# A change to a kernel

A Trainium2 kernel in raw Bass. Each change is traced through the code before it is run; then its result is given, and at the end why.

## The inputs

From the reference program:

~~~python
D_MODEL = 1024
BATCH = 1
SEQ = 256
DEPTH = 1
DEC_BATCH = 8
DEC_SEQ = 4
PAST_LEN = 2048
PAGE_SIZE = 128
ML_H = 4
ML_DK = 128
ML_DV = 128
ML_W = ML_H * ML_DV
MLSTM_CHUNK = 64
GD_H = 4
GD_DK = 128
GD_DV = 128
GD_W = GD_H * GD_DV
GD_CONV_CH = 2 * GD_H * GD_DK + GD_W
CONV_W = 4
GDN_CHUNK = 64
XA_H = 4
XA_DH = 128
XA_W = XA_H * XA_DH
MEM_LEN = 256
N_GROUPS = 4
EXPERTS_PER_GROUP = 4
N_EXPERTS = N_GROUPS * EXPERTS_PER_GROUP
TOP_K_IN_GROUP = 2
D_EXPERT = 512
EPS = 1e-6
IN_SIZES = (ML_H * ML_DK, ML_H * ML_DK, ML_W, ML_H, ML_H, ML_W,
            GD_CONV_CH, GD_H, GD_H, GD_W,
            XA_W,
            D_MODEL, D_MODEL, D_MODEL)
N_IN = sum(IN_SIZES)
kernel_name = 'hybrid_mlstm_gdn_memxattn_hmoe_step'
~~~

The reference program's inputs, by name, type and shape:

~~~text
x_prompt: float32 [1, 256, 1024]
x_sample: float32 [8, 4, 1024]
mem_prompt: float32 [1, 256, 1024]
cache_mem_k: float32 [1, 8, 256, 4, 128]
cache_mem_v: float32 [1, 8, 256, 4, 128]
state_mlstm_C: float32 [1, 8, 4, 128, 128]
state_mlstm_n: float32 [1, 8, 4, 128]
state_mlstm_m: float32 [1, 8, 4]
state_gdn_S: float32 [1, 8, 4, 128, 128]
state_gdn_conv: float32 [1, 8, 3, 1536]
norm_mix: float32 [1, 1024]
w_in: float32 [1, 1024, 7696]
b_igate: float32 [1, 4]
b_fgate: float32 [1, 4]
mlstm_norm: float32 [1, 512]
conv_w: float32 [1, 4, 1536]
a_log: float32 [1, 4]
dt_bias: float32 [1, 4]
gdn_norm: float32 [1, 128]
mem_norm: float32 [1, 1024]
w_mem_kv: float32 [1, 1024, 1024]
w_br_mlstm: float32 [1, 512, 1024]
w_br_gdn: float32 [1, 512, 1024]
w_br_xattn: float32 [1, 512, 1024]
w_out: float32 [1, 1024, 1024]
norm_ffn: float32 [1, 1024]
w_router_group: float32 [1, 1024, 4]
b_router_group: float32 [1, 4]
w_router_expert: float32 [1, 1024, 16]
b_router_expert: float32 [1, 16]
w_exp_gate: float32 [1, 16, 1024, 512]
w_exp_up: float32 [1, 16, 1024, 512]
w_exp_down: float32 [1, 16, 512, 1024]
final_norm: float32 [1024]
~~~

## The kernel

This version passes the check below. Parts that the changes do not touch are left out, as marked.

~~~python
from contextlib import ExitStack
import numpy as np
import concourse.bass as bass
from concourse import mybir
F32 = mybir.dt.float32
I32 = mybir.dt.int32
ALU = mybir.AluOpType
ACT = mybir.ActivationFunctionType
AX = mybir.AxisListType
D = 1024
KD = D // 128
SEQ, NB, DS = 256, 8, 4
NS = NB * DS
T = SEQ + NS
TILES = [(0, 128), (128, 128), (SEQ, NS)]
H, DH = 4, 128
W = H * DH
DA = DH + 1
L = 64
NCH = SEQ // L + NB
CW = 4
CCH = 3 * W
NCT = CCH // 128
HIST = CW - 1
MEM = 256
G, EG = 4, 4
E = G * EG
FE = 512
SLOTS = 64
EPS = 1e-6
NEG = -1e30
RING, UNIT = 6, 4096
RING0 = 4
NSCRAP = 40
ARENA, SMALL = 19056, 1620
QSCALE = DH ** -0.5
PASSES = -(-T // SLOTS)
LEVELS = 6
O_Q, O_K, O_V = 0, W, 2 * W
O_IF = 3 * W
O_MO = O_IF + 2 * H
O_GQKV = O_MO + W
O_GAB = O_GQKV + CCH
O_GOUT = O_GAB + 2 * H
O_XQ = O_GOUT + W
O_GATE = O_XQ + W
C_ID, C_NEGP, C_NEGS, C_LVL = 0, 128, 256, 288
C_SEL = C_LVL + LEVELS * 128
C_BROW = C_SEL + H * 128
C_BCOL = C_BROW + NB * NS
C_IOTA = C_BCOL + NB
C_TRI = C_IOTA + SLOTS
C_FIRST = C_TRI + 128
C_N = C_FIRST + 3 * EG
C_RST = C_N
C_ALL = C_RST + T
# ... lines 57 to 76 left out
def bc(ap, *shape):
    return ap.to_broadcast(list(shape))
def build(nc, a, out):
    ctx = ExitStack()
    def sb(name, *shape):
        return ctx.enter_context(nc.sbuf_tensor(name, list(shape), F32))
    def sem(name):
        return ctx.enter_context(nc.semaphore(name))
# ... lines 85 to 87 left out
    hT = sb("hT", 128, KD, T)
# ... lines 89 to 91 left out
    flag = ctx.enter_context(nc.sbuf_tensor("flag", [1, 1], I32))
    PS = ctx.enter_context(nc.psum_tensor("PS", [128, 8, 512], F32))
    ident = cst[:, C_ID:C_ID + 128]
    at = [0]
    def tiny(*shape):
        n = int(np.prod(shape[1:]))
        v = small[0:shape[0], at[0]:at[0] + n]
        at[0] += n
        assert at[0] <= SMALL
        if len(shape) == 3:
            v = v.rearrange("p (a b) -> p a b", b=shape[2])
        if len(shape) == 4:
            v = v.rearrange("p (a b c) -> p a b c", b=shape[2], c=shape[3])
        return v
    def place(start, *shape):
        n = int(np.prod(shape[1:]))
        assert start + n <= ARENA, (start, shape)
        v = arena[0:shape[0], start:start + n]
        if len(shape) == 3:
            v = v.rearrange("p (a b) -> p a b", b=shape[2])
        if len(shape) == 4:
            v = v.rearrange("p (a b c) -> p a b c", b=shape[2], c=shape[3])
        return v, start + n
    NV = 2 * KD + H + 1 + NB * H
# ... lines 116 to 133 left out
    COL_RS, COL_W, COL_IW, COL_EN, COL_G, COL_B, COL_EG, COL_KD = range(8)
# ... lines 135 to 139 left out
    def filled(name):
        b, n = uses[name]
        return full[b], n + 1
    def bank_of(name):
        return PS[:, uses[name][0], :]
    def freed(name):
        return free[uses[name][0]]
    dve_step, act_step, pool_step = sem("dve_step"), sem("act_step"), sem("pool_step")
    steps = {"dve": 0, "act": 0, "pool": 0}
    def dstep(ins):
        steps["dve"] += 1
        ins.then_inc(dve_step, 1)
        nc.vector.wait_ge(dve_step, steps["dve"])
    def astep(ins):
        steps["act"] += 1
        ins.then_inc(act_step, 1)
        nc.scalar.wait_ge(act_step, steps["act"])
    S = {}
    def sg(name):
        if name not in S:
            S[name] = sem(name)
        return S[name]
    def taken(name):
        b, n = uses[name]
        return free[b], n + 1
    def lv(t, k):
        return LEVELS * t + k
    def spare(start, *shape):
        n = int(np.prod(shape[1:]))
        assert start + n <= (RING - RING0) * UNIT
        v = ring[0:shape[0], RING0:RING, :].rearrange("p a b -> p (a b)")[:, start:start + n]
        if len(shape) == 3:
            v = v.rearrange("p (a b) -> p a b", b=shape[2])
        if len(shape) == 4:
            v = v.rearrange("p (a b c) -> p a b c", b=shape[2], c=shape[3])
        return v, start + n
# ... lines 176 to 184 left out
    memk, p = place(p, 128, 2, W)
    cin, p = place(A0, 128, NCT, HIST + SEQ)
    cis, p = place(p, 128, NCT, NB * (HIST + DS))
    B0 = p
# ... lines 189 to 260 left out
    vnb[0], _ = place(q, NS, NB, DH)
    Ss[0], q = spare(S0_, 128, NB, DH)
    Ss[1], q = spare(q, 128, NB, DH)
    Ss[2], q = spare(0, 128, NB, DH)
    Ss[3], q = spare(q, 128, NB, DH)
    vnb[1], q = spare(q, NS, NB, DH)
    x2, p = place(ARENA - 3 * D, 128, 3, D)
    h2p, p = place(0, 128, 3, D)
    h2T, p = place(p, 128, KD, T)
    Pm, p = place(p, 128, 3, E * SLOTS)
    Pw, p = place(p, 128, 3, E * SLOTS)
    PwT, p = place(p, 128, E // 2, T)
    hg, p = place(p, 128, KD, 4 * SLOTS)
    assert p <= ARENA - 3 * D
    gfin = hT[:, :, :].rearrange("p a b -> p (a b)")[:, 0:D]
    outp, p = place(3 * D, 128, D)
    ea, p = place(p, 128, 2, 256)
    actb, p = place(p, 128, 2, 256)
    actT = [brT[0][:, :, :].rearrange("p a b -> p (a b)")[:, 256 * j:256 * j + 256] for j in range(2)]
    pws = [brT[1][:, :, :].rearrange("p a b -> p (a b)")[:, T * j:T * j + T] for j in range(2)]
    LG = tiny(128, 3, 20)
    oh = tiny(128, 3, 4)
    oh1 = tiny(128, 3, 4)
    oh2 = tiny(128, 3, 4)
    rtmp = tiny(128, 3, 4)
    rt1 = tiny(128, 12, 3)
    msk = tiny(128, 3, E)
    cmb = tiny(128, 3, E)
    rkm = tiny(128, 3, E)
    le4 = tiny(128, 3, E)
    wr = tiny(128, KD, 20)
# ... lines 292 to 295 left out
    ROW_I, ROW_F, ROW_A, ROW_B = (R0[:, j, :] for j in range(4))
    ROW_Z, ROW_E = R1[:, 0:2, :], R1[:, 2:4, :]
    ROW_RS, ROW_W, ROW_IW, ROW_EN = (R1[:, j, :] for j in range(4))
    ROW_M, ROW_BC, ROW_G, ROW_KD = (R2[:, j, :] for j in range(4))
    ROW_RL, ROW_EG = ROW_BC, ROW_A
    def forms(t):
        if t < 2:
            return qTt, kTt, qwTt, dT, sT
        return [sform[:, j, :] for j in range(5)]
    w_in = a["w_in"][0]
    def cols_of(w, c):
        return w[:, c:c + 512].rearrange("(c p) n -> p c n", p=128)
# ... lines 308 to 320 left out
    for n in range(2):
        units.append((("out", n), cols_of(a["w_out"][0], n * 512)))
    NU = len(units)
    unit_no = {name: n for n, (name, _) in enumerate(units)}
    unit_last = {}
    def unit_ready(name):
        n = unit_no[name]
        return ring_full[n % RING0], 16 * (n // RING0 + 1)
    def unit(name):
        return ring[:, unit_no[name] % RING0, :]
    GROUP = [("hg", j, 4 + j) for j in range(4)]
    for pr_ in range(2):
        e0, e1 = 2 * pr_, 2 * pr_ + 1
        GROUP += [("gu", e0, 0), ("gu", e1, 1), ("aT", e0, 2), ("aT", e1, 2)]
        GROUP += [("dn", 2 * pr_, 3), ("dn", 2 * pr_ + 1, 4)]
        GROUP += [("y", 6 * pr_ + j, 5 + j % 3) for j in range(6)]
    g_uses, g_count = {}, [0] * 8
    for kind, j, b in GROUP:
        g_uses[(kind, j)] = (b, g_count[b])
        g_count[b] += 1
    SLOT_T = [3, 3, 2, 0, 0, 0, 0, 0]
    g_base = [0] * 8
    UPG = 12
    G_UNITS = [("g", 0), ("u", 0), ("g", 1), ("u", 1), ("d", 0), ("d", 1),
               ("g", 2), ("u", 2), ("g", 3), ("u", 3), ("d", 2), ("d", 3)]
    g_unit = {x: n for n, x in enumerate(G_UNITS)}
    G_LAST = [("gu", 0), ("gu", 0), ("gu", 1), ("gu", 1), ("dn", 1), ("dn", 1),
              ("gu", 2), ("gu", 2), ("gu", 3), ("gu", 3), ("dn", 3), ("dn", 3)]
    G_SLOTS = [4, 5, 2, 3, 0, 1]
    slot_before = [max((n for n in range(NU) if n % RING0 == s_), default=-1) if s_ < RING0 else -1
                   for s_ in range(RING)]
    def gslot(x):
        return G_SLOTS[g_unit[x] % RING]
    def gready(x, p, g):
        s_ = gslot(x)
        before = slot_before[s_] // RING0 + 1
        return ring_full[s_], (4 * p + g) * (16 * UPG // RING) + 16 * (before + g_unit[x] // RING + 1)
    def g_order(kind, j, p, g):
        b, n = g_uses[(kind, j)]
        return b, (4 * p + g) * g_count[b] + (p * SLOT_T[b]) + (g_base[b] + n)
    def gfilled(kind, j, p, g):
        b, n = g_order(kind, j, p, g)
        return full[b], n + 1
    def gtaken(kind, j, p, g):
        b, n = g_order(kind, j, p, g)
        return free[b], n
    def moved(kind, j, p, g):
        b, n = g_order(kind, j, p, g)
        return free[b], n + 1
    def t_order(e, p):
        b = e % 3
        return b, p * (4 * g_count[b] + SLOT_T[b]) + (g_base[b] - SLOT_T[b] + e // 3)
    def gbank(kind, j):
        return PS[:, g_uses[(kind, j)][0], :]
    def gfull(kind, j):
        return full[g_uses[(kind, j)][0]]
    def gfree(kind, j):
        return free[g_uses[(kind, j)][0]]
    FILL = [[[0], [1], [2], [3], [4]], [[5], [6], [7], [], [8]], [[9], [], [10], [11], [], []]]
    PARTS = [(j, nn, t, x) for j in (0, 2) for nn in range(2) for t in range(3) for x in ((0, 1, 2) if t < 2 else (3,))]
    PART_AT = [{"raw": 2, "forms": 2, "KK": 1, "level": 1, "vn": 1, "hb": 1}] * 2 + \
# ... lines 382 to 384 left out
    def _(pe):
        def use(name, b):
            uses[name] = (b, count[b])
            if count[b]:
                pe.wait_ge(free[b], count[b])
            count[b] += 1
            return PS[:, b, :]
# ... lines 392 to 405 left out
        def samples(o, src, chunks, w, done):
            for k in range(chunks):
                for c in range(4):
                    ins = pe.matmul(o[NS * c:NS * c + NS, 0:128], src[:, k, SEQ:T], w(k)[:, 128 * c:128 * c + 128],
                                    start=(k == 0), stop=(k == chunks - 1))
            ins.then_inc(done, 1)
# ... lines 412 to 455 left out
        for t, (t0, n) in enumerate(TILES):
# ... lines 457 to 470 left out
        def masked_rows(name, b, row, t):
            t0, n = TILES[t]
            neg = cst[0:n, C_NEGS:C_NEGS + n] if t == 2 else cst[0:n, C_NEGP:C_NEGP + n]
            o = use(name, b)
            pe.matmul(o[0:n, 0:H * n].rearrange("p (h l) -> p h l", h=H), ident[0:n, 0:n],
                      bc(neg.unsqueeze(1), n, H, n), start=True, stop=False)
            for h in range(H):
                ins = pe.matmul(o[0:n, h * n:(h + 1) * n], cst[0:H, C_SEL + 128 * h:C_SEL + 128 * h + n],
                                row[:, t0:t0 + n], start=False, stop=(h == H - 1))
            ins.then_inc(full[b], 1)
        def turn(name, b, src, n):
            o = use(name, b)
            for h in range(H):
                ins = pe.transpose(o[:, h * n:(h + 1) * n], src[:, 128 * h:128 * h + 128], ident[0:n, 0:n])
            ins.then_inc(full[b], 1)
        def fill(k):
            b = 6 + k % 2
            u, c = f"g{k // 4}", k % 4
            if c == 0:
                pe.wait_ge(*unit_ready(u))
            o = use(("cv", k), b)
            for kk in range(KD):
                ins = pe.matmul(o[:, 0:T], unit(u)[:, 512 * kk + 128 * c:512 * kk + 128 * c + 128],
                                hT[:, kk, :], start=(kk == 0), stop=(kk == KD - 1))
            ins.then_inc(full[b], 1)
            unit_last[u] = ("cv", k)
        def fill_at(t, point):
            for k in FILL[t][point]:
                fill(k)
        def first_forms(t):
            n = TILES[t][1]
            pe.wait_ge(*taken(("q", t)))
            turn(("qT", t), 0, q_t[0:n, t, :], n)
            pe.wait_ge(*taken(("k", t)))
            turn(("kT", t), 1, k_t[0:n, t, :], n)
            masked_rows(("dl", t), 3, ROW_RL, t)
        first_forms(0)
        for t, (t0, n) in enumerate(TILES):
# ... lines 509 to 581 left out
        def scores(so, b):
            pe.wait_ge(*taken(("KbT", b, 0)))
            pe.wait_ge(*taken(("KbT", b, 1)))
            for h in range(H):
                ins = pe.matmul(so[NS * h:NS * h + NS, 0:MEM], qm[:, h, NS * b:NS * b + NS], KTb[b % 2][:, h, :],
                                start=(b == 0), stop=(b == NB - 1))
            if b == NB - 1:
                ins.then_inc(full[6], 1)
            else:
                ins.then_inc(sg("K_read"), 1)
        def turn_keys(b):
            pe.wait_ge(sg(f"Kb{b % 2}"), 16 * (b // 2 + 1))
            for g in range(2):
                bk = 2 + g + 2 * (b % 2)
                o = use(("KbT", b, g), bk)
                for h in (2 * g, 2 * g + 1):
                    for m in range(2):
                        ins = pe.transpose(o[:, MEM * (h % 2) + 128 * m:MEM * (h % 2) + 128 * m + 128],
                                           Kb[b % 2][:, m, 128 * h:128 * h + 128], ident)
                ins.then_inc(full[bk], 1)
# ... lines 602 to 608 left out
        for t, (t0, n) in enumerate(TILES):
# ... lines 610 to 701 left out
        def part_at(t, point):
            for _ in range(PART_AT[t][point]):
                if parts_done[0] < len(PARTS):
                    merge_part(*PARTS[parts_done[0]])
                    parts_done[0] += 1
# ... lines 707 to 710 left out
        def turn_raw(t):
            t0, n = TILES[t]
            for g in range(3):
                o = use(("raw", t, g), g)
                for c in range(4):
                    ins = pe.transpose(o[0:n, 128 * c:128 * c + 128], cvT[:, 4 * g + c, t0:t0 + n], ident)
                ins.then_inc(full[g], 1)
            masked_rows(("dG", t), 3, rowG, t)
        turn_raw(0)
        for t, (t0, n) in enumerate(TILES):
# ... lines 721 to 857 left out
        def turn_mixed(t, hf):
            pe.wait_ge(sg("mixed"), 3 * hf + t + 1)
            t0, n = TILES[t]
            o = use(("mixT", t, hf), hf)
            if t == 2:
                pe.transpose(o[:, 0:128], mixs[:, hf, :], ident).then_inc(full[hf], 1)
                return
            for c in range(4):
                ins = pe.transpose(o[:, c * n:(c + 1) * n],
                                   mixed[0:n, t, 512 * hf + 128 * c:512 * hf + 128 * c + 128],
                                   ident[0:n, 0:n])
            ins.then_inc(full[hf], 1)
        for nn in range(2):
# ... lines 871 to 882 left out
        for t, (t0, n) in enumerate(TILES):
# ... lines 884 to 894 left out
        for t, (t0, n) in enumerate(TILES):
# ... lines 896 to 902 left out
        for t, (t0, n) in enumerate(TILES):
# ... lines 904 to 907 left out
        for u, (t0, n) in enumerate(TILES):
            ins = pe.matmul(o[0:1, 3 * E:4 * E], ones[0:n, 0:1], msk[0:n, u, :], start=(u == 0), stop=(u == 2))
        ins.then_inc(full[2], 1)
        def slots_T(p=None):
            for e in range(E // 2):
                if p is None:
                    o = use(("PwT", e), e % 3)
                else:
                    b, n = t_order(e, p)
                    pe.wait_ge(free[b], n)
                    o = PS[:, b, :]
                for t, (t0, n) in enumerate(TILES):
                    ins = pe.transpose(o[:, t0:t0 + n], Pw[0:n, t, 128 * e:128 * e + 128], ident[0:n, 0:n])
                ins.then_inc(full[e % 3], 1)
        pe.wait_ge(sg("Pm"), 1)
        slots_T()
        for b in range(8):
            g_base[b] = count[b]
        def group(p, g):
            for j in range(4):
                pe.wait_ge(*gtaken("hg", j, p, g))
                o = gbank("hg", j)
                for c in (2 * j, 2 * j + 1):
                    for t, (t0, n) in enumerate(TILES):
                        ins = pe.matmul(o[:, 256 * (c % 2):256 * (c % 2) + 256], h2p[0:n, t, 128 * c:128 * c + 128],
                                        Pm[0:n, t, bass.ds(g * 256, 256)], start=(t == 0), stop=(t == 2))
                ins.then_inc(gfull("hg", j), 1)
            for pr_ in range(2):
                for e in (2 * pr_, 2 * pr_ + 1):
                    if e == 0:
                        pe.wait_ge(*moved("hg", 3, p, g))
                    pe.wait_ge(*gready(("g", e), p, g))
                    pe.wait_ge(*gready(("u", e), p, g))
                    pe.wait_ge(*gtaken("gu", e, p, g))
                    o = gbank("gu", e)
                    s0 = gslot(("g", e))
                    for k in range(KD):
                        for hf in range(2):
                            ins = pe.matmul(o[64 * hf:64 * hf + 64, :], hg[:, k, 64 * e:64 * e + 64],
                                            ring[:, s0:s0 + 2, 512 * k + 256 * hf:512 * k + 256 * hf + 256],
                                            start=(k == 0), stop=(k == KD - 1))
                    ins.then_inc(gfull("gu", e), 1)
                if pr_ == 1:
                    scatter(0, p, g)
                for e in (2 * pr_, 2 * pr_ + 1):
                    pe.wait_ge(sg("act"), (4 * p + g) * 4 + (e + 1))
                    pe.wait_ge(*gtaken("aT", e, p, g))
                    o = gbank("aT", e)
                    for c in range(2):
                        ins = pe.transpose(o[:, 128 * c:128 * c + 128], actb[:, e % 2, 128 * c:128 * c + 128], ident)
                    ins.then_inc(gfull("aT", e), 1)
                for e in (2 * pr_, 2 * pr_ + 1):
                    pe.wait_ge(*moved("aT", e, p, g))
                for x in range(2):
                    pe.wait_ge(*gready(("d", 2 * pr_ + x), p, g))
                for nn in range(2):
                    pe.wait_ge(*gtaken("dn", 2 * pr_ + nn, p, g))
                for nn in range(2):
                    o = gbank("dn", 2 * pr_ + nn)
                    for c in range(4):
                        hf, cc = c // 2, c % 2
                        for x in range(2):
                            w = ring[:, gslot(("d", 2 * pr_ + x)), D * c + 512 * nn:D * c + 512 * nn + 512]
                            ins = pe.matmul(o[64 * x:64 * x + 64, :],
                                            actT[x][:, 128 * cc + 64 * hf:128 * cc + 64 * hf + 64], w,
                                            start=(c == 0), stop=(c == 3))
                    ins.then_inc(gfull("dn", 2 * pr_ + nn), 1)
            scatter(1, p, g)
        def scatter(pr_, p, g):
            pe.wait_ge(sg("pws"), (4 * p + g) * 2 + (pr_ + 1))
            for nn in range(2):
                pe.wait_ge(*moved("dn", 2 * pr_ + nn, p, g))
            for t, (t0, n) in enumerate(TILES):
                for nn in range(2):
                    j = 6 * pr_ + 2 * t + nn
                    pe.wait_ge(*gtaken("y", j, p, g))
                    pe.matmul(gbank("y", j)[0:n, :], pws[pr_][:, t0:t0 + n], outp[:, 512 * nn:512 * nn + 512],
                              start=True, stop=True).then_inc(gfull("y", j), 1)
        with pe.Fori(0, G) as g:
            group(0, g)
        pe.wait_ge(sg("flag"), 1)
        most = pe.value_load(flag[0:1, 0:1], min_val=0, max_val=T)
        with pe.If(most > SLOTS):
            with pe.Fori(1, PASSES) as p:
                pe.wait_ge(sg("Pm"), p + 1)
                slots_T(p)
                with pe.Fori(0, G) as g:
                    group(p, g)
    @block.sync
    def _(sp):
        for j in (3, 4):
            sp.dma_start(xin[:, j, :], a["mem_prompt"][0, 128 * (j - 3):128 * (j - 2), :]).then_inc(sg(f"xin{j}"), 16)
        r = 0
        for x, n in ((a["norm_mix"][0], KD), (a["mem_norm"][0], KD), (a["mlstm_norm"][0], H),
# ... lines 1002 to 1007 left out
        for j, (t0, n) in enumerate(TILES):
# ... lines 1009 to 1019 left out
        def load_group(p, g, first):
            for u, (kind, e) in enumerate(G_UNITS):
                if first and G_SLOTS[u % RING] >= RING0 and u < RING:
                    if u == 0:
                        sp.wait_ge(*filled(("hbT", 2)))
                        sp.wait_ge(sg("Ss_out"), 16 * H)
                elif first and u < RING:
                    sp.wait_ge(*filled(unit_last[units[slot_before[G_SLOTS[u]]][0]]))
                elif u < RING:
# ... lines 1029 to 1031 left out
                else:
                    sp.wait_ge(*gfilled(*G_LAST[u - RING], p, g))
                w = {"g": "w_exp_gate", "u": "w_exp_up", "d": "w_exp_down"}[kind]
                if kind == "d":
# ... lines 1036 to 1040 left out
        def prev_order(kind, j, p, g):
            b, n = g_uses[(kind, j)]
            if isinstance(g, int):
                if g:
                    return (4 * p + (g - 1)) * g_count[b] + p * SLOT_T[b] + (g_base[b] + n + 1)
                return (4 * p - 1) * g_count[b] + (p - 1) * SLOT_T[b] + (g_base[b] + n + 1)
            return (4 * p + g) * g_count[b] + p * SLOT_T[b] + (g_base[b] + n + 1 - g_count[b])
# ... lines 1048 to 1057 left out
        for t, (t0, n) in enumerate(TILES):
            y = out["y_prompt"][0, t0:t0 + n, :] if t < 2 else out["y_sample"].rearrange("b s d -> (b s) d")
            sp.wait_ge(sg("y"), t + 1)
            sp.dma_start(y, x2[0:n, t, :]).then_inc(sg("y_out"), 16)
        sp.wait_ge(sg("y_out"), 48)
    @block.gpsimd
    def _(pool):
# ... lines 1065 to 1088 left out
        pool.wait_ge(sg("rows"), 1)
        pool.dma_start(out["m_p"][0].rearrange("b h -> h b"), ROW_M[:, SEQ - 1:SEQ], allow_slow_non_contiguous=True).then_inc(sg("m_out"), 16)
        pool.dma_start(out["m_s"][0].rearrange("b h -> h b"), ROW_M[:, SEQ + DS - 1:T:DS], allow_slow_non_contiguous=True).then_inc(sg("m_out"), 16)
        for h in range(H):
            pool.dma_start(Cs[:, h, :, 0:DH], a["state_mlstm_C"][0, :, h].rearrange("b k v -> k b v")) \
# ... lines 1094 to 1136 left out
        for t, (t0, n) in enumerate(TILES):
            x = a["x_prompt"][0, t0:t0 + n, :] if t < 2 else a["x_sample"].rearrange("b s d -> (b s) d")
            pool.dma_start(x2[0:n, t, :], x).then_inc(sg("x2_in"), 16)
        pool.wait_ge(*filled((("out", 1), 2)))
        pool.dma_start(gfin, a["final_norm"].partition_broadcast(128)).then_inc(sg("gfin_in"), 16)
# ... lines 1142 to 1144 left out
    def _(act):
        def run(o, i, f, **kw):
            return act.activation(o, i, f, **kw)
# ... lines 1148 to 1154 left out
        def copy_out(name, o, i, scale=1.0, wait=True):
            if wait:
                act.wait_ge(*filled(name))
            run(o, i, ACT.Copy, scale=scale).then_inc(freed(name), 1)
        def rows_out(name, t, o, scale, f=ACT.Copy, done=None):
            act.wait_ge(*filled((name, t)))
            if t < 2:
                ins = run(o[:, t, :], bank_of((name, t)), f, scale=scale)
            else:
                for c in range(4):
                    ins = run(o[0:NS, t, 128 * c:128 * c + 128], bank_of((name, t))[NS * c:NS * c + NS, 0:128], f,
                              scale=scale)
            ins.then_inc(done or freed((name, t)), 1)
# ... lines 1168 to 1179 left out
        for t, (t0, n) in enumerate(TILES):
            rows_out("q", t, q_t, 1.0)
        for t, (t0, n) in enumerate(TILES):
# ... lines 1183 to 1190 left out
        for t, (t0, n) in enumerate(TILES):
            rows_out("mo", t, mo, 0.5, ACT.Tanh)
        def fill_at(t, point):
            for k in FILL[t][point]:
                act.wait_ge(*filled(("cv", k)))
                run(cvT[:, k, :], bank_of(("cv", k))[:, 0:T], ACT.Copy, scale=cwT[:, k, NB * HIST + HIST:NB * HIST + CW])
                run(cin[:, k, HIST:], bank_of(("cv", k))[:, 0:SEQ], ACT.Copy)
                run(cis[:, k, :].rearrange("p (b s) -> p b s", b=NB)[:, :, HIST:],
                    bank_of(("cv", k))[:, SEQ:T].rearrange("p (b s) -> p b s", b=NB), ACT.Copy) \
                    .then_inc(freed(("cv", k)), 1)
        act.preload_act_table_set("natural_log_exp_and_others")
        for t, (t0, n) in enumerate(TILES):
# ... lines 1203 to 1240 left out
        def gate_out(t):
            wd = 512 if t < 2 else 128
            act.wait_ge(*filled(("gout", t)))
            if t:
                act.wait_ge(*taken(("gout", t - 1)))
            run(gtmp[:, 0:wd], bank_of(("gout", t))[:, 0:wd], ACT.Tanh, scale=0.5).then_inc(sg("gout_e"), 1)
# ... lines 1247 to 1252 left out
        for t, (t0, n) in enumerate(TILES):
# ... lines 1254 to 1259 left out
        for t, (t0, n) in enumerate(TILES):
            copy_out(("xqT", t), xqT[:, :, t0:t0 + n],
                     bank_of(("xqT", t))[:, 0:H * n].rearrange("p (h l) -> p h l", h=H))
        def keys_out(b):
            if b >= 2:
                act.wait_ge(sg("K_read"), b - 1)
            copy_out(("KbT", b, 1), KTb[b % 2][:, 2:4, :].rearrange("p h m -> p (h m)"),
                     bank_of(("KbT", b, 1)))
# ... lines 1268 to 1296 left out
        def merge_out(j, nn, t):
            wd = 512 if t < 2 else 128
            act.wait_ge(*filled(("mg", j, nn, t)))
            if steps_m[0] >= 2:
                act.wait_ge(sg("sig_read"), steps_m[0] - 1)
            run(sig[:, steps_m[0] % 2, 0:wd], bank_of(("mg", j, nn, t))[:, 0:wd], ACT.Tanh, scale=0.5) \
                .then_inc(freed(("mg", j, nn, t)), 1)
            steps_m[0] += 1
        def part():
            j, nn, t, x = PARTS[parts_done[0]]
            parts_done[0] += 1
            if x >= 2:
                merge_out(j, nn, t)
        def part_at(t, point):
            for _ in range(PART_AT[t][point]):
                if parts_done[0] < len(PARTS):
                    part()
        for t, (t0, n) in enumerate(TILES):
# ... lines 1315 to 1366 left out
        for nn in range(2):
# ... lines 1368 to 1372 left out
        def rms_x2(t, n, where):
            astep(run(where[0:n, :], x2[0:n, t, :], ACT.Square, accum_out=rst[0:n, t:t + 1]))
            astep(run(rst[0:n, t:t + 1], rst[0:n, t:t + 1], ACT.Ln, scale=1.0 / D, bias=EPS))
            run(rst[0:n, t:t + 1], rst[0:n, t:t + 1], ACT.Exp, scale=-0.5).then_inc(sg("rst"), 1)
        act.preload_act_table_set("natural_log_exp_and_others")
        for t, (t0, n) in enumerate(TILES):
            act.wait_ge(sg("x2"), t + 1)
            rms_x2(t, n, Pm[:, 0, :])
        act.wait_ge(sg("lge"), 1)
# ... lines 1382 to 1384 left out
        def slots_out(p=None):
            for e in range(E // 2):
                b, k = uses[("PwT", e)] if p is None else t_order(e, p)
                act.wait_ge(full[b], k + 1)
                run(PwT[:, e, :], PS[:, b, 0:T], ACT.Copy).then_inc(free[b], 1)
        slots_out()
        act.preload_act_table_set("exp_and_others")
        def group(p, g):
            it = 4 * p + g
            for pr_ in range(2):
                act.wait_ge(sg("pws_free"), it * 2 + (pr_ + 1))
                run(pws[pr_], PwT[:, bass.ds(g * 2 + pr_, 1), :].rearrange("p a t -> p (a t)"), ACT.Copy) \
                    .then_inc(sg("pws"), 1)
            for pr_ in range(2):
                for e in (2 * pr_, 2 * pr_ + 1):
                    act.wait_ge(*gfilled("gu", e, p, g))
                    act.wait_ge(sg("ea_free"), it * 4 + (e + 1))
                    run(ea[:, e % 2, :], gbank("gu", e)[:, 0:256], ACT.Tanh, scale=0.5).then_inc(sg("ea"), 1)
                for e in (2 * pr_, 2 * pr_ + 1):
                    act.wait_ge(*gfilled("aT", e, p, g))
                    if e < 2:
                        act.wait_ge(sg("act_free"), it * 4 + (e + 1))
                    else:
                        act.wait_ge(*gfilled("dn", 1, p, g))
                    run(actT[e % 2], gbank("aT", e)[:, 0:256], ACT.Copy).then_inc(gfree("aT", e), 1)
                act.wait_ge(*gfilled("dn", 2 * pr_, p, g))
                act.wait_ge(sg("outp_free"), it * 2 + (pr_ + 1))
                run(outp[:, 0:512], gbank("dn", 2 * pr_), ACT.Copy).then_inc(gfree("dn", 2 * pr_), 1)
        with act.Fori(0, G) as g:
            group(0, g)
        act.wait_ge(sg("flag"), 1)
        most = act.value_load(flag[0:1, 0:1], min_val=0, max_val=T)
        with act.If(most > SLOTS):
            with act.Fori(1, PASSES) as p:
                slots_out(p)
                with act.Fori(0, G) as g:
                    group(p, g)
        act.preload_act_table_set("natural_log_exp_and_others")
        for t, (t0, n) in enumerate(TILES):
            act.wait_ge(sg("x3"), 1)
            rms_x2(t, n, Pw[:, 0, :])
    @block.vector
    def _(dve):
        tt, ts, stt = dve.tensor_tensor, dve.tensor_scalar, dve.scalar_tensor_tensor
        cp = dve.tensor_copy
        marks = [0]
        def mark(sem_, n=1):
            marks[0] = (marks[0] + 1) % NSCRAP
            dve.memset(scrap[:, marks[0]:marks[0] + 1], 0.0).then_inc(sem_, n)
        dve.wait_ge(*filled("vec"))
        cp(vecT, bank_of("vec")[:, 0:NV]).then_inc(freed("vec"), 1)
        for i, j in enumerate((3, 4, 0, 1, 2)):
            n = NS if j == 2 else 128
            dve.wait_ge(sg("rstd"), i + 1)
            ts(xin[0:n, j, :], xin[0:n, j, :], rstd[0:n, j:j + 1], None, ALU.mult).then_inc(sg("x_norm"), 1)
        dve.wait_ge(*taken("vec"))
        for j in (3, 4, 0, 1, 2):
            n = NS if j == 2 else 128
            for hf in range(2):
                g0 = (V_MEM if j > 2 else V_MIX) + 4 * hf
                dst = memT[:, 4 * hf:4 * hf + 4, 128 * (j - 3):128 * (j - 2)] if j > 2 else \
                    hT[:, 4 * hf:4 * hf + 4, TILES[j][0]:TILES[j][0] + n]
                dve.wait_ge(*filled(("xT", j, hf)))
                tt(dst, bank_of(("xT", j, hf))[:, 0:4 * n].rearrange("p (c l) -> p c l", c=4),
                   bc(vecT[:, g0:g0 + 4].unsqueeze(2), 128, 4, n), ALU.mult).then_inc(freed(("xT", j, hf)), 1)
        dve.wait_ge(*filled("crow"))
        cp(cwT, bank_of("crow")[:, 0:NCT * (NB * HIST + CW)].rearrange("p (c r) -> p c r", c=NCT)) \
            .then_inc(freed("crow"), 1)
        dve.wait_ge(sg("small_in"), 16 * 9)
# ... lines 1454 to 1468 left out
        dstep(dve.tensor_tensor_scan(ROW_G, rset, ROW_A, 0.0, ALU.mult, ALU.add))
        dstep(dve.tensor_tensor_scan(ROW_M[:, 0:SEQ], ROW_F[:, 0:SEQ], ROW_I[:, 0:SEQ], 0.0, ALU.add, ALU.max))
        def steps_of(r):
            return r[:, SEQ:T].rearrange("p (b s) -> p b s", b=NB)
        def chunks_of(r):
            return r[:, 0:SEQ].rearrange("p (c s) -> p c s", c=SEQ // L)
        fs, is_, ms = steps_of(ROW_F), steps_of(ROW_I), steps_of(ROW_M)
        for s in range(DS):
# ... lines 1477 to 1479 left out
        dstep(tt(ROW_RL, ROW_BC, ROW_M, ALU.subtract))
        nch = SEQ // L
        for part, c, n in ((chunks_of, nch, L), (steps_of, NB, DS)):
            rl, rs, g, m = part(ROW_RL), part(ROW_RS), part(ROW_G), part(ROW_M)
            tt(part(ROW_W), rs, bc(rl[:, :, n - 1:n], H, c, n), ALU.add)
            tt(part(ROW_KD), bc(g[:, :, n - 1:n], H, c, n), g, ALU.subtract)
            if c == nch:
                tt(part(ROW_IW)[:, 1:, :], rl[:, 1:, :], bc(m[:, 0:c - 1, n - 1:n], H, c - 1, n), ALU.add)
                cp(part(ROW_IW)[:, 0, :], rl[:, 0, :])
            else:
                ins = tt(part(ROW_IW), rl, bc(m0.unsqueeze(2), H, c, n), ALU.add)
        ins.then_inc(sg("rowX"), 1)
        dve.wait_ge(sg("x_norm"), 5)
        for t, (t0, n) in enumerate(TILES):
# ... lines 1494 to 1496 left out
            if t < 2:
                ins = cp(va[:, :, 0:DH], bank_of(("v", t)).rearrange("p (h v) -> p h v", h=H))
            else:
                for h in range(H):
                    ins = cp(va[:, h, 0:DH], bank_of(("v", t))[NS * h:NS * h + NS, 0:DH])
            ins.then_inc(freed(("v", t)), 1)
        for t, (t0, n) in enumerate(TILES):
            dve.wait_ge(*taken(("mo", t)))
            dstep(ts(mo[0:n, t, :], mo[0:n, t, :], 0.5, 0.5, ALU.mult, ALU.add))
        dve.memset(cin[:, :, 0:HIST], 0.0)
        cp(cis.rearrange("p c (b s) -> p c b s", b=NB)[:, :, :, 0:HIST],
           cwT[:, :, 0:NB * HIST].rearrange("p c (b s) -> p c b s", b=NB))
        dve.wait_ge(sg("memk_out"), 32)
        dve.memset(Cp, 0.0).then_inc(sg("C0"), 1)
        dve.wait_ge(*filled("cols"))
        for t, (t0, n) in enumerate(TILES):
            src = bank_of("cols")[0:n, 32 * t:32 * t + 32].rearrange("p (q h) -> p q h", h=H)
            ins = cp(cols[0:n, t, :, :], src)
            steps["dve"] += 1
            ins.then_inc(dve_step, 1)
        dve.wait_ge(dve_step, steps["dve"])
        for t, (t0, n) in enumerate(TILES):
# ... lines 1519 to 1521 left out
        dve.wait_ge(*filled("dec"))
        dstep(cp(dec, bank_of("dec")[:, 0:H * NCH].rearrange("p (h c) -> p h c", h=H)))
        cp(gl, bank_of("dec")[:, H * NCH:2 * H * NCH].rearrange("p (h c) -> p h c", h=H)) \
            .then_inc(freed("dec"), 1)
        dve.wait_ge(*taken("dec"))
        def spread(c, t, n, width=DH):
            return bc(cols[0:n, t, c, :].unsqueeze(2), n, H, width)
        def heads(x):
            return x.rearrange("p (h v) -> p h v", h=H)
# ... lines 1531 to 1544 left out
        for t, (t0, n) in enumerate(TILES):
# ... lines 1546 to 1551 left out
            if t == 1:
                dve.wait_ge(*filled(("num", 0, 1)))
            cp(qwx[:, 0:H * n], bank_of(("qwT", t))[:, 0:H * n]).then_inc(freed(("qwT", t)), 1)
            dve.wait_ge(*taken(("dl", t)))
            dve.wait_ge(*filled(("sc", t)))
# ... lines 1557 to 1561 left out
            def update(t, c):
                ch = 2 * t + c
                for g in range(2):
                    dve.wait_ge(*filled(("Cu", t, c, g)))
                    for h in (2 * g, 2 * g + 1):
                        u = bank_of(("Cu", t, c, g))[:, (h % 2) * DA:(h % 2 + 1) * DA]
                        ins = stt(Cp[:, h, :], Cp[:, h, :], dec[:, h, ch:ch + 1], u, ALU.mult, ALU.add)
                    ins.then_inc(freed(("Cu", t, c, g)), 1)
                dve.wait_ge(*taken(("Cu", t, c, 1)))
            if t < 2:
# ... lines 1572 to 1577 left out
                if t == 1:
                    cp(nst[:, NB * H:], Cp[:, :, DH]).then_inc(sg("Cp"), 1)
            else:
                dve.wait_ge(sg("Cs_in"), 16 * H)
# ... lines 1582 to 1587 left out
                def masked_values(h):
                    if h >= 2:
                        dve.wait_ge(*filled(("Cs", h - 2, 2)))
                    tt(vblk[h % 2], bc(v_a[0:n, t, h * DA:(h + 1) * DA].unsqueeze(1), n, NB, DA),
                       bc(cst[0:n, C_BCOL:C_BCOL + NB].unsqueeze(2), n, NB, DA), ALU.mult) \
                        .then_inc(sg("vblk"), 1)
                masked_values(0)
                for h in range(H):
# ... lines 1596 to 1603 left out
                    dve.wait_ge(*taken(("Cs", h, 2)))
                    cp(nst[:, h:NB * H:H], Cs[:, h, :, DH]).then_inc(sg("Cs"), 1)
                    if h < 2:
                        conv_tap(t - 1, 1 + h)
# ... lines 1608 to 1645 left out
        def gate_out(t):
            n = TILES[t][1]
            dve.wait_ge(sg("gout_e"), t + 1)
            if t < 2:
                ins = stt(gout[:, t, :], gtmp, 1.0, bank_of(("gout", t)), ALU.add, ALU.mult)
            else:
                for c in range(4):
                    r = slice(n * c, n * c + n)
                    ins = stt(gout[0:n, t, 128 * c:128 * c + 128], gtmp[r, 0:128], 1.0,
                              bank_of(("gout", t))[r, 0:128], ALU.add, ALU.mult)
            ins.then_inc(freed(("gout", t)), 1)
        def silu(g):
            e = stmp[:, g % 2, :]
            v = cvT[:, 4 * g:4 * g + 4, :].rearrange("p c t -> p (c t)")
            dve.wait_ge(sg("silu_e"), g + 1)
            dstep(ts(e, e, 0.5, 0.5, ALU.mult, ALU.add))
            tt(v, v, e, ALU.mult).then_inc(sg("cvT"), 1)
            dve.wait_ge(sg("cvT"), g + 1)
# ... lines 1664 to 1667 left out
        def keys_out(b):
            dve.wait_ge(*filled(("KbT", b, 0)))
            if b >= 2:
                dve.wait_ge(sg("K_read"), b - 1)
            cp(KTb[b % 2][:, 0:2, :].rearrange("p h m -> p (h m)"), bank_of(("KbT", b, 0))) \
                .then_inc(freed(("KbT", b, 0)), 1)
        keys_out(0)
        keys_out(1)
        for i in range(2):
# ... lines 1677 to 1688 left out
            dve.wait_ge(*filled(("prT", i, 1)))
            cp(prT[:, 1, :], bank_of(("prT", i, 1))).then_inc(freed(("prT", i, 1)), 1)
            keys_out(2 + i)
            silu(i)
# ... lines 1693 to 1731 left out
        def part():
            j, nn, t, x = PARTS[parts_done[0]]
            parts_done[0] += 1
            if x >= 2:
                merge_out(j, nn, t)
        def part_at(t, point):
            for _ in range(PART_AT[t][point]):
                if parts_done[0] < len(PARTS):
                    part()
        dve.memset(Sp, 0.0).then_inc(sg("S0"), 1)
        for t, (t0, n) in enumerate(TILES):
# ... lines 1743 to 1767 left out
            dve.wait_ge(*filled(("kbT", t)))
            cp(kbT[:, 0:H * n], bank_of(("kbT", t))[:, 0:H * n]).then_inc(freed(("kbT", t)), 1)
            dve.wait_ge(*filled(("qdT", t)))
            cp(qdT[:, 0:H * n], bank_of(("qdT", t))[:, 0:H * n]).then_inc(freed(("qdT", t)), 1)
            dve.wait_ge(*taken(("dG", t)))
            dve.wait_ge(*filled(("KK", t)))
# ... lines 1774 to 1784 left out
            def between(lev):
                mk_ = cst[0:n, C_LVL + 128 * lev:C_LVL + 128 * lev + n]
                tt(blocks(Ak[lev % 2]), blocks(AT), bc(mk_.unsqueeze(1), n, H, n), ALU.mult) \
                    .then_inc(sg("ATk"), 1)
# ... lines 1789 to 1835 left out
                def masked_values(h):
                    if h >= 2:
                        dve.wait_ge(*filled(("So2", h - 2, 1)))
                    tt(vnb[h % 2], bc(vn[0:n, 128 * h:128 * h + 128].unsqueeze(1), n, NB, DH),
                       bc(cst[0:n, C_BCOL:C_BCOL + NB].unsqueeze(2), n, NB, DH), ALU.mult).then_inc(sg("vnb"), 1)
# ... lines 1841 to 1867 left out
        def mixed_out(t, hf):
            t0, n = TILES[t]
            dve.wait_ge(*filled(("mixT", t, hf)))
            ts(mixT[:, 4 * hf:4 * hf + 4, t0:t0 + n],
               bank_of(("mixT", t, hf))[:, 0:4 * n].rearrange("p (c l) -> p c l", c=4),
               0.5, None, ALU.mult).then_inc(freed(("mixT", t, hf)), 1)
        for nn in range(2):
# ... lines 1875 to 1880 left out
        def scale_x2(t):
            n = TILES[t][1]
            dve.wait_ge(sg("rst"), t + 1)
            ts(h2p[0:n, t, :].rearrange("p (c f) -> p f c", c=KD), x2[0:n, t, :].rearrange("p (f c) -> p f c", c=KD),
               rst[0:n, t:t + 1], None, ALU.mult).then_inc(sg("h2p"), 1)
        for t, (t0, n) in enumerate(TILES):
            for nn in range(2):
                name = (("out", nn), t)
                dve.wait_ge(*filled(name))
                if t < 2:
                    xx = x2[:, t, 512 * nn:512 * nn + 512]
                    ins = tt(xx, xx, bank_of(name), ALU.add)
                else:
                    for c in range(4):
                        xx = x2[0:NS, t, 512 * nn + 128 * c:512 * nn + 128 * c + 128]
                        ins = tt(xx, xx, bank_of(name)[NS * c:NS * c + NS, 0:128], ALU.add)
                ins.then_inc(freed(name), 1)
            mark(sg("x2"))
            if t:
                scale_x2(t - 1)
        scale_x2(2)
        for t, (t0, n) in enumerate(TILES):
# ... lines 1903 to 1910 left out
        for t, (t0, n) in enumerate(TILES):
# ... lines 1912 to 1917 left out
        def best(o, x, m):
            dstep(dve.tensor_reduce(m, x, AX.X, ALU.max))
            dstep(tt(oh2, x, w4(m), ALU.is_equal))
            dstep(dve.tensor_tensor_scan(le12, first, flat(oh2), 0.0, ALU.mult, ALU.add))
            dstep(stt(flat(o), le12, 1.0, flat(oh2), ALU.is_equal, ALU.mult))
# ... lines 1923 to 1951 left out
        for t, (t0, n) in enumerate(TILES):
            stt(rkm[0:n, t, :], bank_of("rank")[0:n, E * t:E * t + E], 1.0, msk[0:n, t, :], ALU.add, ALU.mult)
        dstep(dve.tensor_reduce(rt1[0:1, 11, 0:1], bank_of("rank")[0:1, 3 * E:4 * E], AX.X, ALU.max))
        cp(flag[0:1, 0:1], rt1[0:1, 11, 0:1]).then_inc(sg("flag"), 1)
        mark(freed("rank"), 1)
        def choices(p):
            k = 0
            def then(ins):
                nonlocal k
                k += 1
                ins.then_inc(sg("choice"), 1)
                dve.wait_ge(sg("choice"), 3 * p + k)
            then(ts(le4, rkm, -1.0, None, ALU.add))
            P4 = [Pm[0:n, t, :].rearrange("p (e j) -> p e j", e=E) for t, (t0, n) in enumerate(TILES)]
            W4 = [Pw[0:n, t, :].rearrange("p (e j) -> p e j", e=E) for t, (t0, n) in enumerate(TILES)]
            for t, (t0, n) in enumerate(TILES):
                ins = tt(P4[t], bc(cst[0:n, C_IOTA:C_IOTA + SLOTS].unsqueeze(1), n, E, SLOTS),
                         bc(le4[0:n, t, :].unsqueeze(2), n, E, SLOTS), ALU.is_equal)
            then(ins)
            for t, (t0, n) in enumerate(TILES):
                ins = tt(W4[t], P4[t], bc(cmb[0:n, t, :].unsqueeze(2), n, E, SLOTS), ALU.mult)
            then(ins)
            mark(sg("Pm"))
        choices(0)
        mark(sg("pws_free"), 2)
        mark(sg("ea_free"), 2)
        mark(sg("act_free"), 2)
        mark(sg("outp_free"), 1)
        def group(p, g):
            it = 4 * p + g
            for j in range(4):
                dve.wait_ge(*gfilled("hg", j, p, g))
                tt(hg[:, 2 * j:2 * j + 2, :], gbank("hg", j).rearrange("p (c l) -> p c l", c=2),
                   bc(gffn[:, 2 * j:2 * j + 2].unsqueeze(2), 128, 2, 256), ALU.mult).then_inc(gfree("hg", j), 1)
            for pr_ in range(2):
                for e in (2 * pr_, 2 * pr_ + 1):
                    ee, ab = ea[:, e % 2, :], actb[:, e % 2, :]
                    dve.wait_ge(sg("ea"), it * 4 + (e + 1))
                    stt(ee, ee, 1.0, gbank("gu", e)[:, 0:256], ALU.add, ALU.mult).then_inc(sg("silu"), 1)
                    dve.wait_ge(sg("silu"), it * 4 + (e + 1))
                    stt(ab, ee, 0.5, gbank("gu", e)[:, 256:512], ALU.mult, ALU.mult).then_inc(sg("act"), 1)
                    dve.wait_ge(sg("act"), it * 4 + (e + 1))
                    mark(gfree("gu", e), 1)
                    mark(sg("ea_free"), 1)
                if pr_ == 1:
                    add_y(0, p, g)
                dve.wait_ge(*gfilled("dn", 2 * pr_ + 1, p, g))
                if pr_ == 1:
                    pass
                dve.wait_ge(sg("outp_free"), it * 2 + (pr_ + 1))
                cp(outp[:, 512:1024], gbank("dn", 2 * pr_ + 1)).then_inc(gfree("dn", 2 * pr_ + 1), 1)
            add_y(1, p, g)
            mark(sg("act_free"), 4)
            mark(sg("pws_free"), 2)
        def add_y(pr_, p, g):
            it = 4 * p + g
            for t, (t0, n) in enumerate(TILES):
                for nn in range(2):
                    j = 6 * pr_ + 2 * t + nn
                    dve.wait_ge(*gfilled("y", j, p, g))
                    xx = x2[0:n, t, 512 * nn:512 * nn + 512]
                    ins = tt(xx, xx, gbank("y", j)[0:n, :], ALU.add)
                    ins.then_inc(gfree("y", j), 1)
            mark(sg("outp_free"), 1)
        with dve.Fori(0, G) as g:
            group(0, g)
        dve.wait_ge(sg("flag"), 1)
        most = dve.value_load(flag[0:1, 0:1], min_val=0, max_val=T)
        with dve.If(most > SLOTS):
            with dve.Fori(1, PASSES) as p:
                for e in (2, 3):
                    dve.wait_ge(*moved("dn", e, p - 1, G - 1))
                dve.wait_ge(*moved("y", 11, p - 1, G - 1))
                ts(rkm, rkm, -float(SLOTS), None, ALU.add).then_inc(sg("shift"), 1)
                dve.wait_ge(sg("shift"), p)
                choices(p)
                with dve.Fori(0, G) as g:
                    group(p, g)
        mark(sg("x3"), 1)
        dve.wait_ge(sg("gfin_in"), 16)
        for t, (t0, n) in enumerate(TILES):
            dve.wait_ge(sg("rst"), 4 + t)
            stt(x2[0:n, t, :], x2[0:n, t, :], rst[0:n, t:t + 1], gfin[0:n, :], ALU.mult, ALU.mult) \
                .then_inc(sg("y"), 1)
    ctx.close()
_OUTS = [("y_prompt", (1, SEQ, D)), ("y_sample", (NB, DS, D)),
         ("mem_k", (1, 1, MEM, H, DH)), ("mem_v", (1, 1, MEM, H, DH)),
         ("C_p", (1, 1, H, DH, DH)), ("n_p", (1, 1, H, DH)), ("m_p", (1, 1, H)), ("S_p", (1, 1, H, DH, DH)),
         ("conv_p", (1, 1, HIST, CCH)),
         ("C_s", (1, NB, H, DH, DH)), ("n_s", (1, NB, H, DH)), ("m_s", (1, NB, H)), ("S_s", (1, NB, H, DH, DH)),
         ("conv_s", (1, NB, HIST, CCH))]
def kernel(**inputs):
    import concourse.bacc as bacc
    from concourse.bass_utils import run_bass_kernel_spmd
    nc = bacc.Bacc("TRN2", target_bir_lowering=False, num_devices=1)
    arrays, a, out = {}, {}, {}
    for name in inputs:
        x = np.ascontiguousarray(inputs[name])
        arrays[f"in_{name}"] = x
        a[name] = nc.dram_tensor(f"in_{name}", x.shape, mybir.dt.from_np(x.dtype), kind="ExternalInput").ap()
    arrays["in_table"] = constants()
    a["table"] = nc.dram_tensor("in_table", (128, C_ALL), F32, kind="ExternalInput").ap()
    for name, shape in _OUTS:
        out[name] = nc.dram_tensor(f"out_{name}", shape, F32, kind="ExternalOutput").ap()
# ... lines 2056 to 2059 left out
~~~

## The check

Each version is built for the chip and then run in the instruction-level simulator with its race detector on. The run must end, and the outputs must be finite and agree with the reference within bounds. A version can fail by a data race, a semaphore race, a deadlock, NaN or inf, wrong values, a read of memory that it has not written, or a refusal by the build. The simulator fills memory that was never written with NaN and refuses most reads of bytes that still belong to an earlier tile.

## Change 1, to the kernel above

~~~diff
--- before.py
+++ after.py
@@ -273,6 +273,7 @@
     hg, p = place(p, 128, KD, 4 * SLOTS)
     assert p <= ARENA - 3 * D
     gfin = hT[:, :, :].rearrange("p a b -> p (a b)")[:, 0:D]
+    ysum = hT[:, :, :].rearrange("p a b -> p (a b)")[:, D:D + 256]
     outp, p = place(3 * D, 128, D)
     ea, p = place(p, 128, 2, 256)
     actb, p = place(p, 128, 2, 256)
@@ -333,7 +334,7 @@
         e0, e1 = 2 * pr_, 2 * pr_ + 1
         GROUP += [("gu", e0, 0), ("gu", e1, 1), ("aT", e0, 2), ("aT", e1, 2)]
         GROUP += [("dn", 2 * pr_, 3), ("dn", 2 * pr_ + 1, 4)]
-        GROUP += [("y", 6 * pr_ + j, 5 + j % 3) for j in range(6)]
+        GROUP += [("y", 5 * pr_ + j, 5 + (5 * pr_ + j) % 3) for j in range(5)]
     g_uses, g_count = {}, [0] * 8
     for kind, j, b in GROUP:
         g_uses[(kind, j)] = (b, g_count[b])
@@ -934,14 +935,14 @@
                 ins.then_inc(gfull("hg", j), 1)
             for pr_ in range(2):
                 for e in (2 * pr_, 2 * pr_ + 1):
-                    if e == 0:
-                        pe.wait_ge(*moved("hg", 3, p, g))
                     pe.wait_ge(*gready(("g", e), p, g))
                     pe.wait_ge(*gready(("u", e), p, g))
                     pe.wait_ge(*gtaken("gu", e, p, g))
                     o = gbank("gu", e)
                     s0 = gslot(("g", e))
                     for k in range(KD):
+                        if e == 0 and k % 2 == 0:
+                            pe.wait_ge(*moved("hg", k // 2, p, g))
                         for hf in range(2):
                             ins = pe.matmul(o[64 * hf:64 * hf + 64, :], hg[:, k, 64 * e:64 * e + 64],
                                             ring[:, s0:s0 + 2, 512 * k + 256 * hf:512 * k + 256 * hf + 256],
@@ -977,12 +978,20 @@
             pe.wait_ge(sg("pws"), (4 * p + g) * 2 + (pr_ + 1))
             for nn in range(2):
                 pe.wait_ge(*moved("dn", 2 * pr_ + nn, p, g))
-            for t, (t0, n) in enumerate(TILES):
+            for t, (t0, n) in enumerate(TILES[0:2]):
                 for nn in range(2):
-                    j = 6 * pr_ + 2 * t + nn
+                    j = 5 * pr_ + 2 * t + nn
                     pe.wait_ge(*gtaken("y", j, p, g))
-                    pe.matmul(gbank("y", j)[0:n, :], pws[pr_][:, t0:t0 + n], outp[:, 512 * nn:512 * nn + 512],
+                    pe.matmul(gbank("y", j), pws[pr_][:, t0:t0 + n], outp[:, 512 * nn:512 * nn + 512],
                               start=True, stop=True).then_inc(gfull("y", j), 1)
+            j = 5 * pr_ + 4
+            pe.wait_ge(*gtaken("y", j, p, g))
+            for nn in range(2):
+                for c in range(4):
+                    ins = pe.matmul(gbank("y", j)[NS * c:NS * c + NS, 128 * nn:128 * nn + 128], pws[pr_][:, SEQ:T],
+                                    outp[:, 512 * nn + 128 * c:512 * nn + 128 * c + 128], start=True, stop=True,
+                                    skip_group_check=True)
+            ins.then_inc(gfull("y", j), 1)
         with pe.Fori(0, G) as g:
             group(0, g)
         pe.wait_ge(sg("flag"), 1)
@@ -1421,7 +1430,7 @@
                     group(p, g)
         act.preload_act_table_set("natural_log_exp_and_others")
         for t, (t0, n) in enumerate(TILES):
-            act.wait_ge(sg("x3"), 1)
+            act.wait_ge(sg("x3"), 1 + t // 2)
             rms_x2(t, n, Pw[:, 0, :])
     @block.vector
     def _(dve):
@@ -1974,6 +1983,7 @@
             mark(sg("Pm"))
         choices(0)
         mark(sg("pws_free"), 2)
+        dstep(dve.memset(ysum, 0.0))
         mark(sg("ea_free"), 2)
         mark(sg("act_free"), 2)
         mark(sg("outp_free"), 1)
@@ -2005,13 +2015,15 @@
             mark(sg("pws_free"), 2)
         def add_y(pr_, p, g):
             it = 4 * p + g
-            for t, (t0, n) in enumerate(TILES):
+            for t in range(2):
                 for nn in range(2):
-                    j = 6 * pr_ + 2 * t + nn
+                    j = 5 * pr_ + 2 * t + nn
                     dve.wait_ge(*gfilled("y", j, p, g))
-                    xx = x2[0:n, t, 512 * nn:512 * nn + 512]
-                    ins = tt(xx, xx, gbank("y", j)[0:n, :], ALU.add)
-                    ins.then_inc(gfree("y", j), 1)
+                    xx = x2[:, t, 512 * nn:512 * nn + 512]
+                    tt(xx, xx, gbank("y", j), ALU.add).then_inc(gfree("y", j), 1)
+            j = 5 * pr_ + 4
+            dve.wait_ge(*gfilled("y", j, p, g))
+            tt(ysum, ysum, gbank("y", j)[:, 0:256], ALU.add).then_inc(gfree("y", j), 1)
             mark(sg("outp_free"), 1)
         with dve.Fori(0, G) as g:
             group(0, g)
@@ -2021,13 +2033,21 @@
             with dve.Fori(1, PASSES) as p:
                 for e in (2, 3):
                     dve.wait_ge(*moved("dn", e, p - 1, G - 1))
-                dve.wait_ge(*moved("y", 11, p - 1, G - 1))
+                dve.wait_ge(*moved("y", 9, p - 1, G - 1))
                 ts(rkm, rkm, -float(SLOTS), None, ALU.add).then_inc(sg("shift"), 1)
                 dve.wait_ge(sg("shift"), p)
                 choices(p)
                 with dve.Fori(0, G) as g:
                     group(p, g)
         mark(sg("x3"), 1)
+        dve.wait_ge(sg("x3"), 1)
+        ytmp = Pw[0:NS, 2, :]
+        for nn in range(2):
+            for c in range(4):
+                ins = cp(ytmp[:, 512 * nn + 128 * c:512 * nn + 128 * c + 128],
+                         ysum[NS * c:NS * c + NS, 128 * nn:128 * nn + 128])
+        dstep(ins)
+        tt(x2[0:NS, 2, :], x2[0:NS, 2, :], ytmp, ALU.add).then_inc(sg("x3"), 1)
         dve.wait_ge(sg("gfin_in"), 16)
         for t, (t0, n) in enumerate(TILES):
             dve.wait_ge(sg("rst"), 4 + t)
~~~

### Trace

1. The hunks, in order.
   - `ysum`: flattened `hT` columns 1024:1280.
   - `GROUP`: ten y entries instead of twelve, banks `5 + (5 * pr_ + j) % 3`. `g_uses` and `g_count` for banks 5 to 7 follow.
   - PE `group`: the single wait `moved("hg", 3)` becomes `moved("hg", k // 2)` at even k of expert 0.
   - PE `scatter`: prompt tiles use j = 5·pr_ + 2t + nn. The sample tile becomes one bank of eight matmuls at partitions 32c, columns 128nn.
   - ACT: the last wait becomes `1 + t // 2` on x3.
   - DVE setup: `dstep(dve.memset(ysum, 0.0))`.
   - DVE `add_y`: four adds of 512 columns and one [128, 256] add into `ysum`.
   - DVE pass loop: `moved("y", 9, ...)`.
   - DVE tail: a wait on x3, eight copies from `ysum` to `ytmp` (Pw slot 2), and an add into x2 that increments x3.

2. Is `ysum` inside `hT`, and dead there? `hT` has 8·288 = 2304 columns and `gfin` takes 0:1024, so 1024:1280 is in bounds and clear of the `gfin` DMA. The visible readers of `hT` are PE projections such as `fill`. Before `choices(0)` DVE passes `dve.wait_ge(*filled(name))` for `("out", 1)`, tile 2. The pool uses that same event before overwriting `hT` with `gfin`. PE matmuls complete in program order, so the earlier readers are done. Lines 292-295 are left out; no printed line gives another alias of `hT`.

3. Bank order. For pr_ 0, y0..y4 take banks 5,6,7,5,6. For pr_ 1, y5..y9 take (5+j)%3 = 2,0,1,2,0, that is banks 7,5,6,7,5. With `hg` 1, 2, 3 ahead:
   - bank 5: hg1, y0, y3, y6, y9, count 5
   - bank 6: hg2, y1, y4, y7, count 4
   - bank 7: hg3, y2, y5, y8, count 4

   PE issues y in ascending j and DVE consumes in ascending j, so n within each bank matches on both sides. Does a constant still assume 5 everywhere? `g_order` and `prev_order` read `g_count[b]`, and `SLOT_T` is zero for these banks. `G_LAST` names only gu and dn. Part of `load_group` is left out; its printed `gfilled(*G_LAST[u - RING], p, g)` wait uses those kinds.

4. Values by hand, base B, p = 0. At g = 0 in bank 5, PE y0 waits free ≥ B+1 (hg1 moved), y3 waits B+2, y6 B+3, y9 B+4. DVE's y9 add raises it to B+5. At g = 1, hg1 waits `gtaken` = 5 + B, which is met. Bank 6 at g = 1: 4 + B, reached after hg2, y1, y4, y7. At g = 3, y9 needs 15 + B + 4, and the last add gives B+20. For p = 1, `moved("y", 9, 0, 3)` is (3)·5 + B + 4 + 1 = B + 20, which equals that last increment.

5. Does the split hg wait expose unmoved data? DVE writes `hg[:, 2 * j:2 * j + 2, :]` and increments `gfree("hg", j)`. At k = 0 PE waits for j 0, covering chunks 0 and 1; at k = 6 it waits for j 3, covering 6 and 7. Experts 1 to 3 come after all four waits. The removed wait covered only j 3 and relied on DVE order, so nothing is lost. Could PE stall for ever mid accumulation? DVE's hg multiplies need only the `full` increments already issued before the gu loop. No cycle.

6. The sample scatter. Output `[NS * c:NS * c + NS, 128 * nn:...]` starts at 0, 32, 64 or 96; lhsT is `pws[pr_][:, SEQ:T]`, 128×32; rhs is 128×128. `samples` in the same kernel uses this geometry. The second nn uses `start=True` in the same bank and quadrants as the first. The Trainium skill's PSUM page says such a start clears bits over the bank and quadrant but keeps data. The nn = 0 products have already stopped and nothing more is added to them, so they survive. The `rank` bank likewise starts a later group in quadrant 0 and still has its earlier columns read. `skip_group_check` appears in no other printed line; its acceptance by the builder cannot be closed here. The increment sits on the last matmul, and matmuls complete in order.

7. Does DVE read unwritten PSUM? `gbank("y", j)[:, 0:256]` spans 128 partitions and 256 columns; four c times two nn fill exactly that. Prompt tiles fill all 512 columns.

8. Read-after-write on x2 now crosses banks: y0 (bank 5) and y5 (bank 7) both update x2[:,0,0:512]. Is there an order? After `add_y(0)`, DVE's mark raises `outp_free`, and `dve.wait_ge(sg("outp_free"), it * 2 + 2)` must see it before the copy into outp. PE's scatter(1) waits for that copy, so y5 is filled later still. The mark follows y0's add on DVE's FIFO queue; `mark(sg("x2"))` publishes x2 to ACT in the same way.

   Across groups, y0 needs y5 of the previous group finished. DVE passed `gfilled("hg", 3)`, for which PE waited on free[7] after y8, which follows y5. Ordered.

9. `ysum` itself. Memset, then dstep's wait, then the y4 add (free[6]). PE's y7 takes bank 6 and waits for that increment; y9 follows y7, and DVE waits for y9 before its add. The next group's y4 follows hg1, which waited for y9's release in bank 5. Every pair has a wait.

10. outp and pws reuse. `mark(sg("outp_free"), 1)` follows the wait for y 5·pr_+4, PE's last outp reader in that half. `mark(sg("pws_free"), 2)` follows y9. Both remain after the last read. The mark count is unchanged.

11. dve_step: both added dsteps lie outside Fori and If, so the Python count equals the runtime count on both branches.

12. Tail. `mark(sg("x3"), 1)` gives 1 and DVE waits for 1, so the y9 add has finished. `ytmp` is Pw slot 2. PE's `slots_T` readers finished before the group matmuls DVE waited on. ACT's scratch is Pw slot 0, columns 0:1024, disjoint from 2048:3072. Are copies from partition 32c to 0 legal? Each has one SBUF input, so the two-input quadrant hazard does not arise; `gate_out` already reads `gtmp[r, 0:128]` and writes `gout[0:n]`. The final add has both SBUF inputs at partition 0.

13. Mapping: the bank holds outp column 512nn+128c+i at (32c, 128nn+i). The copy puts `ysum[NS*c, 128*nn]` into `ytmp[512*nn+128*c]`. It matches. `dstep(ins)` waits for the last of eight FIFO copies, as `then(ins)` does in `choices`.

14. ACT. t = 0, 1 wait for x3 ≥ 1, t = 2 for ≥ 2. Only DVE increments x3, and the 2 comes from the add that finishes x2[0:32, 2]. While ACT reads tiles 0 and 1, DVE touches only tile 2. DVE's final multiply of tile 2 waits for rst 6, after ACT. The last add needs nothing from ACT, so no deadlock.

15. Weighing: no ordering, count or mapping fault was found. The riskiest new access is the cross-bank update of x2, closed by DVE's wait on `outp_free` and PE's later `moved("dn", ...)`. What remains open is the builder's treatment of `skip_group_check` and the unseen lines. The forecast is a pass.

Verdict before the run: it passes the check (chance of passing: 89 in 100).

### Result

The version passed the check.

## Why change 1 passed

A near version failed with a data race:

~~~text
RaceCondition: Single-core race (core 0)
READ(hT) without proper synchronization with prior op WRITE(hT) which is DVE instruction #743, but this READ is only synchronized with DVE instructions through #740.
Prior Instruction I-5696 : DVE TensorTensor wait:S[full5]>=R[DVE_tmp_5693] out=[dt.float32@hT_set+1024:[[2304, 128], [1, 256]]] in=[dt.float32@hT_set+1024:[[2304, 128], [1, 256]], dt.float32@PS_set+2560:[[4096, 128], [1, 256]]] op=AluOpType.add  update:S[free5]++1
Current Instruction I-5895 : DVE TensorCopy out=[dt.float32@arena_set+10496:[[19056, 32], [1, 128]]] in=[dt.float32@hT_set+1024:[[2304, 32], [1, 128]]] 
~~~

From that version to this one:

~~~diff
--- before.py
+++ after.py
@@ -2041,4 +2041,5 @@
                     group(p, g)
         mark(sg("x3"), 1)
+        dve.wait_ge(sg("x3"), 1)
         ytmp = Pw[0:NS, 2, :]
         for nn in range(2):
~~~

The easiest place to break was the first tail copy out of `ysum`. The last write there is `tt(ysum, ysum, gbank("y", j)[:, 0:256], ALU.add)` with j = 9. Its only increment goes to `free[5]`, and on the way to the tail of a single-pass run DVE's only later wait is on `flag`, which was raised before the loop and so says nothing of the add. `dve.wait_ge(sg("x3"), 1)` closes the gap. The `mark(sg("x3"), 1)` memset follows the add on DVE's in-order queue, so its increment shows the add complete.

The near version lacks only that wait. Its message names this pair: a TensorTensor add at `hT_set+1024`, reading PSUM at 2560 (bank 5, y9) and updating `free5`, then a TensorCopy from `hT_set+1024` to arena 10496, which is `Pw` slot 2 (8448 + 2048). DVE #743 wrote, while the read was synchronized only through #740.

The message gives the deciding rule: queue order alone does not order a same-engine read after a write. The Trainium skill's VectorE page also says that the DRAIN gives no such safety, but that one intervening DVE op removed the stale read it measured. Four mark memsets stand between this add and copy, so stale data on a chip from the near version is not shown; not run.

Inside the loop, `ysum` adds are ordered through PE's `gtaken` waits.

The trace in hindsight. The forecast was right. Step 12 decided it: it quoted the x3 mark and wait and concluded that the y9 add had finished. Step 9 ordered the adds inside the loop. The counts of 5, 4 and 4 for banks 5, 6 and 7, and B + 20, recount correctly.

Step 14 is false where it says "While ACT reads tiles 0 and 1, DVE touches only tile 2". After rst reaches 4, DVE may multiply tile 0 while ACT still reads tile 1. The tiles are disjoint and each multiply waits for `4 + t`, so the finding stands.

The pass settles that the builder accepts `skip_group_check` here, and that the left-out lines behind steps 2 and 3 hide no fault the check finds.

To carry over. When a DVE accumulator stays in SBUF and a later DVE instruction reads it, find a DVE wait on an increment made by the last add or by a later DVE compute instruction (not a nop), or an explicit drain. An increment that only PE waits on does not order DVE's own read, unless DVE then waits on something PE issues after that wait, as happens inside the loop.
